# A change to a kernel

A Trainium2 kernel in raw Bass. Each change is traced through the code before it is run; then its result is given, and at the end why.

## The inputs

From the reference program:

~~~python
D_MODEL = 1024
BATCH = 1
SEQ = 256
DEPTH = 2
SC_GROUPS = 8
SC_WIDTH = 512
SC_WIDTH_CONV = 3
CF_GROUPS = 8
CF_WIDTH = 512
CF_WIDTH_CONV = 31
EV_IN = 3 * SC_WIDTH + 2 * CF_WIDTH
EV_OUT_IN = SC_WIDTH + CF_WIDTH
LRU_HEADS = 8
LRU_WIDTH = 512
LRU_BLOCK = LRU_WIDTH // LRU_HEADS
LRU_CONV = 4
LRU_C = 8.0
DIL_PATTERNS = ((128, 1), (512, 4), (2048, 16))
N_DIL_GROUPS = len(DIL_PATTERNS)
DIL_HEADS = 4
DIL_HEAD_DIM = 64
DIL_OUT = DIL_HEADS * DIL_HEAD_DIM
DIL_QKV = N_DIL_GROUPS * DIL_OUT
ATTN_BLOCK = 128
OD_IN = 2 * LRU_WIDTH + 3 * DIL_QKV
OD_OUT_IN = LRU_WIDTH + DIL_OUT
D_FF = 2816
FFN_CONV = 3
N_EVEN = (DEPTH + 1) // 2
N_ODD = DEPTH // 2
EPS = 1e-6
N_HEADS = 8
HEAD_DIM = 128
N_KV_HEADS = 2
Q_PER_KV = N_HEADS // N_KV_HEADS
ATTN_WIDTH = N_HEADS * HEAD_DIM
KV_WIDTH = N_KV_HEADS * HEAD_DIM
IDX_HEADS = 8
IDX_DIM = 64
TOPK_MAX = 256
Q_BLOCK = 128
ROPE_THETA = 500000.0
ROPE_FRACTION = 4
SSD_EXPAND = 2
SSD_INNER = SSD_EXPAND * D_MODEL
SSD_GROUPS = 4
def setup_inputs(seed=0):
    out = dict(first_inputs(seed))
    for name, value in second_inputs(seed + 1).items():
        if name != "x":
            out[name + "_2"] = value
    return out
def setup_inputs(seed=0):
    import zlib
    import numpy as np
    out = dict(_drawn_inputs(seed))
    spreads = {}
    factors = {'ev_cf_conv_b': 2.984,
     'ev_cf_ln_b': 5.711,
     'od_lru_ba': 8.0,
     'od_lru_bx': 8.0,
     'od_q_norm_g': 7.817,
     'od_k_norm_g': 8.0,
     'ffn_conv_b': 5.003,
     'norm_mix_w_2': 2.769,
     'ssd_conv_b_2': 7.348,
     'ssd_norm_w_2': 5.156,
     'norm_ffn_w_2': 3.585,
     'ffn_conv_b_2': 7.187,
     'norm_final_w_2': 8.061,
     'ssd_d_2': 4.177}
    for name, (base, spread) in spreads.items():
        noise = np.random.default_rng([zlib.crc32(name.encode()), seed]).standard_normal(out[name].shape)
        drawn = base * np.exp(spread * noise) if base else spread * noise
        out[name] = __import__('jax').numpy.asarray(drawn.astype(out[name].dtype))
    for name, factor in factors.items():
        out[name] = (out[name] * factor).astype(out[name].dtype)
    return out
~~~

## The kernel

This version passes the check below. Parts that the changes do not touch are left out, as marked.

~~~python
from contextlib import ExitStack
import numpy as np
import concourse.bass as bass
from concourse import mybir
F32 = mybir.dt.float32
F32R = mybir.dt.float32r
ALU = mybir.AluOpType
ACT = mybir.ActivationFunctionType
AX_X = mybir.AxisListType.X
P = 128
T = 256
D = 1024
# ... lines 13 to 98 left out
        self.bank, self.use = number % RING, number // RING
# ... lines 100 to 134 left out
def build(nc, dram):
    ctx = ExitStack()
    with ctx:
        def sb(name, shape, dtype=F32):
            return ctx.enter_context(nc.sbuf_tensor(name, shape, dtype))
# ... lines 140 to 171 left out
        s.hid_split = sem("hid_split")
# ... lines 173 to 251 left out
        s.da_p = sem("da_p")
        s.da_tr = sem("da_tr")
        s.da_pt = sem("da_pt")
        s.da_pv = sem("da_pv")
        s.da_out = sem("da_out")
        s.xt_tr = sem("xt_tr")
        s.xt_copied = sem("xt_copied")
        s.a_exp = sem("a_exp")
        s.cum_hi = sem("cum_hi")
        s.cum_lo = sem("cum_lo")
        s.ident_r = sem("ident_r")
        s.ssd_cb = sem("ssd_cb")
        s.ssd_cbm = sem("ssd_cbm")
        s.ssd_abc = sem("ssd_abc")
        s.ssd_seg = sem("ssd_seg")
        s.ssd_exp = sem("ssd_exp")
        s.ssd_m = sem("ssd_m")
        s.ssd_y = sem("ssd_y")
        s.ssd_raw = sem("ssd_raw")
        s.ssd_ydone = sem("ssd_ydone")
        s.bn_sq = sem("bn_sq")
        s.bn_pre = sem("bn_pre")
        s.bn_sum = sem("bn_sum")
        s.bn_std = sem("bn_std")
        s.bn_chain = sem("bn_chain")
        s.ps_chain = sem("ps_chain")
        s.final = sem("final")
        s.out_written = sem("out_written")
        s.w_landed = [[sem(f"w_landed{i}_{half}") for half in range(2)] for i in range(WSLOTS)]
        s.bank_free = [sem(f"bank_free{i}") for i in range(RING)]
        x = sb("x", [P, DC, T])
        h_hi = sb("h_hi", [P, DC, T], F32R)
        h_lo = sb("h_lo", [P, DC, T], F32R)
        sq = sb("sq", [P, DC, T])
        hid_hi = sb("hid_hi", [P, KC, T], F32R)
        hid_lo = sb("hid_lo", [P, KC, T], F32R)
        w_raw = [sb(f"w_raw{i}", [P, 2, HALF]) for i in range(WSLOTS)]
        w_hi = [sb(f"w_hi{i}", [P, 2, HALF], F32R) for i in range(WSLOTS)]
        w_lo = [sb(f"w_lo{i}", [P, 2, HALF], F32R) for i in range(WSLOTS)]
        arena_at = nc.sbuf_base + -nc.sbuf_base % 32
        arena = sb("arena", [P, 74 * T])
        hid_hi_far, hid_lo_far = [nc.alloc_sbuf_tensor_at(f"hid_{part}_far", [P, HID - KC, T], F32R, offset=arena_at + (44 + 6 * i) * T * 4)
                   for i, part in enumerate(("hi", "lo"))]
        sets = ((h_hi, h_lo), (hid_hi, hid_lo))
        def raw_set(layer):
            return sets[layer % 2]
        def scaled_set(layer):
            return sets[1 - layer % 2]
        def norm_set(n):
            return scaled_set(n // 2) if n % 2 else raw_set(n // 2)
        def hid_parts(layer, c, n=1):
            (hi, lo), at = (raw_set(layer), c) if c < KC else ((hid_hi_far, hid_lo_far), c - KC)
            return hi[:, at:at + n, :], lo[:, at:at + n, :]
        par = sb("par", [P, NPARAM, 1])
        cst = sb("cst", [P, NCONST])
        std = sb("std", [P, 2, 2 * T])
        eps = sb("eps", [P, 1])
        acc = sb("acc", [P, 2, 2, T])
        sil = std[:, :, T:2 * T]
        score = arena[:, 57 * T:65 * T].rearrange("p (b n) -> p b n", b=2)
        cum_parts = sb("cum_parts", [P, T], F32R)
        ident_r = sb("ident_r", [P, SH], F32R)
        dt_tok_sb = sb("dt_tok_sb", [P, 4 * SH])
        dt_tok = dt_tok_sb[:, :].rearrange("p (i t h) -> p i t h", i=2, t=2)
        small = sb("small", [P, 64])
        sqf = sq[:, :, :].rearrange("p c t -> p (c t)")
        lin = [psum(f"lin{i}", [P, 2, T]) for i in range(RING)]
        stat = psum("stat", [P, 2 * T])
        logit = psum("logit", [P, 4, T])
        tr = psum("tr", [P, 2 * T])
        def cut(at, chunks):
            return arena[:, at * T:(at + chunks) * T].rearrange("p (c t) -> p c t", t=T)
        gx_first, gx = cut(10, 8), cut(0, 8)
        def gained(n):
            return gx if n else gx_first
        def normed_f32(c):
            return sq[:, c, :] if c < DC // 2 else logit[:, c - DC // 2, :]
# ... lines 329 to 334 stand in the diff
        cf_acc, sc_c, sc_x, diff, sc_acc = (cut(10 + 4 * i, 4) for i in range(5))
        cf_diag = arena[:, 44 * T:44 * T + CF_TAPS * P].rearrange("p (k n) -> p k n", n=P)
        cf_sig = acc[:, :, :, :].rearrange("p b c t -> p (b c) t")
        CF_ORDER = (3, 2, 0, 1)
        lru_xc, lru_gate, lru_r, lru_i, lru_a, lru_th, lru_m, lru_hs = (cut(4 * i, 4) for i in range(8))
        qn, kn = cut(32, 6), cut(38, 6)
        vt = arena[:, 44 * T:50 * T].rearrange("p (t n) -> p t n", t=2)
        qk_sq = cut(50, 4).rearrange("p (b c) t -> p b (c t)", b=2)
        pt1 = (sqf[:, 0:6 * P], arena[:, 54 * T:57 * T])
        gate_w = arena[:, 65 * T:69 * T].rearrange("p (c n) -> p c n", n=P)
        dil = arena[:, 69 * T:69 * T + NDIL]
        q2, k2, v2, qi2, ki2 = cut(0, 8), cut(8, 2), cut(10, 2), cut(12, 4), cut(57, 2)
        xbc = cut(17, XBC_CH)
        zs = cut(41, XCH)
        ix_rel = zs.rearrange("p (b c) t -> p b c t", b=4)
        xtok = [[arena[:, at * T:(at + 2) * T] for at in tile_at] for tile_at in ((12, 14, 8, 10), (57, 59, 61, 63))]
        gates = arena[:, 17 * T:33 * T].rearrange("p (m g t) -> p m g t", g=2, t=T)
        merged = cut(57, 8)
        ix_sc, ix_w = cut(65, 1), cut(66, 2)
        sel = cut(69, 2)
        dtb = cut(71, 3)
        m_buf = arena[:, 0:6 * T].rearrange("p (b c) -> p b c", b=4)
        cbm = arena[:, 6 * T:6 * T + T + P]
        dscr = sq[:, 4:8, :]
        da_score = (sq[:, 4:8, :], cut(65, 4))
        seg = sqf[:, 0:3 * T].rearrange("p (b c) -> p b c", b=2)
        seg_e = sqf[:, 3 * T:6 * T].rearrange("p (b c) -> p b c", b=2)
        y_raw = sq[:, 6:8, :]
        ident = cst[:, CCOL["ident"]:CCOL["ident"] + P]
        def const(name, n=P):
            return cst[:, CCOL[name]:CCOL[name] + n]
        def pcol(name, n=0):
            return par[:, PCOL[name] + n, :]
        def pcol2(l, name, n=0):
            return par[:, P_FIRST + PCOL2[name] + l * P_LAYER + n, :]
        def slab_at(stage, n, l=None):
            return Slab(s, AT[stage] + n if l is None else AT2[stage] + l * PER_LAYER + n)
        def slabs(stage, body, l=None):
            for n in range(COUNT[stage]):
                body(slab_at(stage, n, l), n, n % RING)
        at_bank = [lin[slab_at("od_out", n).bank] for n in (2, 3)]
        XT_ORDER = ((1, 0), (0, 0), (1, 1), (0, 1), (1, 2), (1, 3), (0, 2), (0, 3))
        def split_lo(eng, slab, half):
            if slab is None:
                return
            slab.wait_hi(eng, half)
            part = slice(0, slab.width)
            eng.tensor_tensor(w_lo[slab.slot][:, half, part], w_raw[slab.slot][:, half, part],
                              w_hi[slab.slot][:, half, part].bitcast(F32), ALU.subtract).then_inc(s.w_lo[half], 1)
        def take_over(eng, stage, half, l=None):
            eng.wait_ge(s.w_lo[half], slab_at(stage, 0, l).number + SPLIT_AHEAD)
        def lo_part(eng, lo, whole, hi):
            return eng.tensor_tensor(lo, whole, hi.bitcast(F32), ALU.subtract)
        MERGED = (8, 9, 10, 11, 12, 13, 0, 1)
        ffn_number = {"0": 0, "1": 1}
        def stage_ffn(f, l):
            return ("", FC * (2 + l)) if l is not None else (str(f), FC * ffn_number[str(f)])
        def stage_released(eng, stage, l=None):
            for n in range(max(0, COUNT[stage] - RING), COUNT[stage]):
                slab_at(stage, n, l).wait_released(eng)
        block = ctx.enter_context(nc.Block())
        @block.sync
        def _(sp):
            def stream(stage, l=None):
                def body(slab, n, j):
                    at = n if l is None else l * COUNT[stage] + n
                    part = slice(0, slab.width)
                    for half in range(2):
                        slab.wait_raw_free(sp, half)
                        sp.dma_start(w_raw[slab.slot][:, half, part], dram[stage][at, :, half, part])\
                            .then_inc(s.w_landed[slab.slot][half], 16)
                slabs(stage, body, l)
            for j in range(4):
                sp.dma_start(x[:, 2 * j:2 * j + 2, :], dram["x"][:, 2 * j:2 * j + 2, :]).then_inc(s.x_loaded[j], 16)
            for stage, _n in FIRST:
                stream(stage)
            for l in range(2):
                for stage, _n in SECOND:
                    stream(stage, l)
            for half in range(2):
                sp.wait_ge(s.final, half + 1)
                part = slice(half * DC // 2, (half + 1) * DC // 2)
                sp.dma_start(dram["result"][:, part, :], sq[:, part, :]).then_inc(s.out_written, 16)
            sp.wait_ge(s.out_written, 32)
        @block.gpsimd
        def _(pool):
            def norm_lo(n, chunks):
                hi, lo = norm_set(n)
                for c in chunks:
                    pool.wait_ge(s.h_hi, DC * n + c + 1)
                    pool.wait_ge(s.h_f32, DC * n + c + 1)
                    lo_part(pool, lo[:, c, :], gained(n)[:, c, :], hi[:, c, :]).then_inc(s.h_lo_p, 1)
            def scaled_lo(layer):
                hi, lo = scaled_set(layer)
                for c in range(DC // 2):
                    pool.wait_ge(s.n_hi, DC * layer + c + 1)
                    pool.wait_ge(s.n_f32, DC * layer + c + 1)
                    lo_part(pool, lo[:, c, :], normed_f32(c), hi[:, c, :]).then_inc(s.n_lo_p, 1)
            def add_squares(n, j):
                pool.wait_ge(s.norm_sq, 4 * n + j + 1)
                if j == 2:
                    pool.wait_ge(s.norm_pre, 2 * n + 1)
                pool.tensor_tensor(sq[:, 0:2, :], sq[:, 0:2, :], sq[:, 2 * j:2 * j + 2, :], ALU.add).then_inc(s.norm_pre, 1)
            def residual(stage, n, l=None):
                for k in range(COUNT[stage]):
                    j = k - (COUNT[stage] - 4)
                    split_lo(pool, slab_at(stage, k, l).ahead(SPLIT_AHEAD), 0)
                    if j in (0, 1) and n < 8:
                        norm_lo(n, (2 * j, 2 * j + 1))
                    if j == 2:
                        add_squares(n, 1)
                        add_squares(n, 2)
            def opening(stage, layer, l=None):
                take_over(pool, stage, 1, l)
                for n in range(COUNT[stage]):
                    split_lo(pool, slab_at(stage, n, l).ahead(SPLIT_AHEAD), 0)
                    split_lo(pool, slab_at(stage, n, l).ahead(SPLIT_AHEAD), 1)
                    if n == 0:
                        scaled_lo(layer)
            def weights(stage, l=None, both=False):
                def body(slab, n, j):
                    split_lo(pool, slab.ahead(SPLIT_AHEAD), 0)
                    if both:
                        split_lo(pool, slab.ahead(SPLIT_AHEAD), 1)
                if both:
                    take_over(pool, stage, 1, l)
                slabs(stage, body, l)
            def ffn(f, n, l=None):
                sfx, base = stage_ffn(f, l)
                layer = n // 2 - 1
                def up(off):
                    def body(slab, n, j):
                        hi, lo = hid_parts(layer, n)
                        pool.wait_ge(s.hid_hi, base + off + n + 1)
                        lo_part(pool, lo, prod[:, j % 2:j % 2 + 1, :], hi).then_inc(s.hid_split, 1)
                    return body
                slabs("upA" + sfx, up(0), l)
# ... lines 472 to 477 stand in the diff
            nc.gpsimd.memset(u_pad[:, :, 0:CF_TAPS - 1], 0.0)
            nc.gpsimd.memset(t_pad[:, :, 0:SC_TAPS - 1], 0.0).then_inc(s.pads, 1)
            for b in range(2):
                nc.gpsimd.memset(prod[:, b, :], 0.0).then_inc(s.hid_split, 1)
            norm_lo(0, range(DC // 2))
            for n in range(SPLIT_AHEAD):
                split_lo(pool, Slab(s, n), 0)
            add_squares(0, 1)
            add_squares(0, 2)
            opening("ev_cf", 0)
            for stage in ("ev_sc", "ev_b"):
                weights(stage, both=True)
            residual("ev_out", 1)
            ffn(0, 2)
            opening("od_lru", 1)
            weights("od_qk", both=True)
            weights("od_v", both=True)
            residual("od_out", 3)
            ffn(1, 4)
            for l in range(2):
                opening("kidtwi", 2 + l, l)
                weights("qi", l, both=True)
                for stage in ("k", "q", "v"):
                    weights(stage, l)
                def paired_weights(slab, n, j):
                    later = slab.ahead(SPLIT_AHEAD)
                    later.wait_split(pool, 1)
                    split_lo(pool, later, 0)
                slabs("xbc", paired_weights, l)
                for u in range(4):
                    split_lo(pool, slab_at("z", 2 * u, l).ahead(SPLIT_AHEAD), 0)
                    split_lo(pool, slab_at("z", 2 * u + 1, l).ahead(SPLIT_AHEAD), 0)
                    t, kv = u // 2, u % 2
                    out = (slice(None), slice(kv * QPK, (kv + 1) * QPK), slice(t * P, t * P + P))
                    raw = acc[:, u % 2, :, :].rearrange("p c (a b) -> p (c a) b", b=P)
                    pool.wait_ge(s.da_out, 4 * l + u + 1)
                    a_hi, a_lo = raw_set(2 + l)
                    pool.tensor_copy(a_hi[out], raw).then_inc(s.a_hi, 1)
                    pool.wait_ge(s.a_hi, 4 * l + u + 1)
                    lo_part(pool, a_lo[out], raw, a_hi[out]).then_inc(s.a_lo, 1)
                def ssd_gate(c, j):
                    pool.wait_ge(s.ssd_raw, XCH * l + c + 1)
                    pool.tensor_tensor(zs[:, c, :], y_raw[:, j % 2, :], zs[:, c, :], ALU.mult).then_inc(s.ssd_ydone, 1)
                def gates_weights(slab, n, j):
                    if n >= 1:
                        ssd_gate(2 * n - 1, 1)
                    ssd_gate(2 * n, 0)
                    split_lo(pool, slab.ahead(SPLIT_AHEAD), 0)
                slabs("gates", gates_weights, l)
                def bn_add(g):
                    pool.wait_ge(s.bn_sq, SG * l + g + 1)
                    at = 4 * (g % 2)
                    pool.tensor_tensor(sq[:, at:at + 2, :], sq[:, at:at + 2, :], sq[:, at + 2:at + 4, :], ALU.add)\
                        .then_inc(s.bn_pre, 1)
                bn_add(0)
                bn_add(1)
                for g in range(SG):
                    split_lo(pool, slab_at("pa", g, l).ahead(SPLIT_AHEAD), 0)
                    if g + 2 < SG:
                        bn_add(g + 2)
                weights("ps", l)
                residual("out", 5 + 2 * l, l)
                ffn(None, 6 + 2 * l, l)
        @block.tensor
        def _(pe):
            def passes(out, lhs, rhs, first, last):
                nc.tensor.matmul(out, lhs[0], rhs[0], start=first, stop=False)
                nc.tensor.matmul(out, lhs[0], rhs[1], start=False, stop=False)
                return nc.tensor.matmul(out, lhs[1], rhs[0], start=False, stop=last)
            def h_op(layer):
                return [tuple(part[:, c, :] for part in scaled_set(layer)) for c in range(DC)]
            def raw_op(layer):
                return [tuple(part[:, c, :] for part in raw_set(layer)) for c in range(DC)]
            def hid_op(layer, chunks=range(KC)):
                return [tuple(part[:, 0, :] for part in hid_parts(layer, c)) for c in chunks]
            def tile_of(slab, half, k):
                part = slice(k * P, (k + 1) * P)
# ... lines 555 to 590 left out
            def products(stage, rhs, l=None, waits=no_waits):
                slabs(stage, lambda slab, n, j: slab_products(slab, rhs, waits if n == 0 else no_waits), l)
            def norm_mean(n):
                for k in (0, 1, 6, 7):
                    if k == 0:
                        pe.wait_ge(s.norm_pre, 2 * n + 2)
                    if k == 6:
                        pe.wait_ge(s.norm_sq, 4 * n + 4)
                    mm = nc.tensor.matmul(stat[:, 0:T], const("mean1024"), sq[:, k, :], start=(k == 0), stop=(k == DC - 1))
                mm.then_inc(s.norm_sum, 1)
            def late_products(slab, rhs, early, wait_chunk):
                slab.wait_bank_free(pe)
                for half in range(2):
                    slab.wait_split(pe, half)
                for part in (range(early), range(early, len(rhs))):
                    late_part(slab, rhs, part, len(rhs) - 1, wait_chunk)
            def late_part(slab, rhs, chunks, last, wait_chunk, halves=(0, 1)):
                for half in halves:
                    for k in chunks:
                        if half == 0:
                            wait_chunk(k)
                        mm = passes(lin[slab.bank][:, half, :], tile_of(slab, half, k), rhs[k],
                                    k == 0 and half == 0, k == last and half == 1)
                    if last in chunks:
                        mm.then_inc(s.lin_done, 1)
            def closing(slab_list, rhs, n, waits=no_waits):
                for j, slab in enumerate(slab_list):
                    slab_products(slab, rhs, waits if j == 0 else no_waits)
                if n is not None:
                    norm_mean(n)
            def normed(n):
                def wait_hi(k):
                    pe.wait_ge(s.h_hi, DC * n + k + 1)
                def wait_lo(k):
                    half = DC // 2
                    if k < half:
                        pe.wait_ge(s.h_lo_p, half * n + k + 1)
                    else:
                        pe.wait_ge(s.h_lo_v, half * n + k - half + 1)
                return wait_hi, wait_lo
            def gained_products(slab, operand, n):
                wait_hi, wait_lo = normed(n)
                def wait_chunk(c):
                    wait_hi(c)
                    wait_lo(c)
                late_products(slab, operand, DC - 2, wait_chunk)
                if n == 0:
                    pe.wait_ge(s.loaded, 32)
                norm_mean(n)
            def scaled(layer):
                def wait_hi(k):
                    pe.wait_ge(s.n_hi, DC * layer + k + 1)
                def wait_lo(k):
                    half = DC // 2
                    if k < half:
                        pe.wait_ge(s.n_lo_p, half * layer + k + 1)
                    else:
                        pe.wait_ge(s.n_lo_v, half * layer + k - half + 1)
                return wait_hi, wait_lo
            def ffn(f, n, l=None):
                sfx, base = stage_ffn(f, l)
                ups = 2 + base
                layer = n // 2
                def up(slab, k, j):
                    if k >= 1:
                        slab_products(slab, h_op(layer))
                    else:
                        gained_products(slab, h_op(layer), n)
                slabs("upA" + sfx, up, l)
                def group(g, stage, at):
                    c0, chunks = DOWN_GROUPS[g]
                    rhs = hid_op(layer, [c % HID for c in range(c0, c0 + chunks)])
                    return [slab_at(stage + sfx, at + j, l) for j in range(4)], rhs, \
                        (lambda k: pe.wait_ge(s.hid_split, ups + c0 + k + 1), None)
                slab_list, rhs, waits = group(0, "dnA", 0)
                for j, slab in enumerate(slab_list):
                    slab_products(slab, rhs, waits if j == 0 else no_waits)
                products("upB" + sfx, h_op(layer), l)
                slab_list, rhs, waits = group(1, "dnB", 0)
                for j, slab in enumerate(slab_list):
# ... lines 671 to 676 stand in the diff
                slab_products(slab_at("ev_cf", n), h_op(0), scaled(0) if n == 2 else no_waits)
            def cf_products(taps):
                for k in taps:
                    pe.wait_ge(s.cf_diag, k + 1)
                    mm = nc.tensor.matmul(tr[:, 0:T], cf_diag[:, k, :], u_pad[:, CF_DVE, k:k + T],
                                          start=(k == 0), stop=(k == CF_TAPS - 1))
                if CF_TAPS - 1 in taps:
                    mm.then_inc(s.cf_pe, 1)
            for n in range(COUNT["ev_sc"]):
                slab_products(slab_at("ev_sc", n), h_op(0))
                if n == 0:
                    slab_at("ev_cf", CF_DVE).wait_released(pe)
                cf_products(range(8 * n, min(8 * n + 8, CF_TAPS)))
            products("ev_b", h_op(0))
            pe.wait_ge(s.loaded_later, 64)
            for i, c in enumerate(CF_ORDER):
                pe.wait_ge(s.cf_out, i + 1)
                mm = nc.tensor.matmul(stat[:, 0:T], const("mean512"), cf_acc[:, c, :], start=(i == 0), stop=(i == NC4 - 1))
            mm.then_inc(s.ln_mean, 1)
            for k in range(NC4):
                if k % 2 == 0:
                    pe.wait_ge(s.ln_sq, k // 2 + 1)
                mm = nc.tensor.matmul(tr[:, 0:T], const("mean512"), sq[:, k, :],
                                      start=(k == 0), stop=(k == NC4 - 1))
            mm.then_inc(s.ln_var, 1)
            def wait_mixed(k):
                if k < NC4:
                    pe.wait_ge(s.y_sc_lo, 1)
                else:
                    pe.wait_ge(s.u_lo, k - NC4 + 1)
            ev_out = [slab_at("ev_out", j) for j in range(4)]
            for slab in ev_out[0:2]:
                slab.wait_bank_free(pe)
                for half in range(2):
                    slab.wait_split(pe, half)
                late_part(slab, hid_op(0), range(NC4), KC - 1, wait_mixed)
            for slab in ev_out[0:2]:
                late_part(slab, hid_op(0), range(NC4, KC), KC - 1, wait_mixed)
            closing(ev_out[2:4], hid_op(0), None)
            ffn(0, 1)
            gained_products(slab_at("od_lru", 0), raw_op(1), 2)
            slab_products(slab_at("od_lru", 1), raw_op(1))
            for n in (2, 3):
                slab_products(slab_at("od_lru", n), h_op(1), scaled(1) if n == 2 else no_waits)
            def qk_mean(n):
                pe.wait_ge(s.qk_sq, n + 1)
                if n >= 1:
                    pe.wait_ge(s.qk_std, n)
                nc.tensor.matmul(stat[:, :], const("mean64"), qk_sq[:, n % 2, :],
                                 start=True, stop=True).then_inc(s.qk_sum, 1)
            def lru_gate(i):
                for c in range(NC4):
                    mm = nc.tensor.matmul(logit[:, c, :], gate_w[:, i * NC4 + c, :], lru_xc[:, c, :], start=True, stop=True)
                mm.then_inc(s.lru_gates, 1)
            for n in range(COUNT["od_qk"]):
                slab_products(slab_at("od_qk", n), h_op(1))
                if n >= 1:
                    qk_mean(n - 1)
                if n == 1:
                    stage_released(pe, "od_lru")
                    pe.wait_ge(s.lru_first, 2)
                    lru_gate(0)
                if n == 3:
                    pe.wait_ge(s.lru_r, 1)
                    lru_gate(1)
            out_0, out_operand, OUT_LAST = slab_at("od_out", 0), hid_op(1, range(6)), 5
            def wait_out_chunk(k):
                pe.wait_ge(s.lru_y_lo if k < NC4 else s.att_lo, 1)
            def at_logits(u):
                head, t = u // 2, u % 2
                lo = 64 * (head % 2)
                if u >= 1:
                    pe.wait_ge(s.at_masked, u)
                for g in range(DIL_G):
                    c = (g * DIL_H + head) // 2
                    mm = nc.tensor.matmul(logit[:, g, 0:(t + 1) * P], qn[lo:lo + 64, c, t * P:t * P + P],
                                          kn[lo:lo + 64, c, 0:(t + 1) * P], start=True, stop=True)
# ... lines 754 to 763 left out
            for u in range(2 * DIL_H):
# ... lines 765 to 779 left out
                for b in range(nb):
                    where = tr[:, b * P:b * P + P] if b < 4 else stat[:, T + (b - 4) * P:T + (b - 3) * P]
# ... lines 782 to 797 left out
            def layer(l):
                operand, raw = h_op(2 + l), raw_op(2 + l)
                gained_products(slab_at("kidtwi", 0, l), raw, 4 + 2 * l)
                def index_products(b):
# ... lines 802 to 806 left out
                    for i in range(4):
                        head = 4 * half + i
                        mm = nc.tensor.matmul(logit[:, 2 * (i % 2) + i // 2, 0:(t + 1) * P],
# ... lines 810 to 816 left out
                for t in range(2):
                    mm = nc.tensor.transpose(tr[:, t * IH:(t + 1) * IH], dscr[WI_AT:WI_AT + IH, 2, t * P:t * P + P],
# ... lines 819 to 824 left out
                def da_logits(u):
                    t, kv = u // 2, u % 2
                    n = (t + 1) * P
                    for i in range(QPK):
                        mm = nc.tensor.matmul(logit[:, i, 0:n], q2[:, kv * QPK + i, t * P:t * P + P],
                                              k2[:, kv, 0:n], start=True, stop=True)
                    mm.then_inc(s.da_logits, 1)
                def dt_by_token():
                    pe.wait_ge(s.dt_chain, DT_LINKS * (l + 1))
                    pe.wait_ge(s.wi_copied, l + 1)
                    for i, row in enumerate((0, 2)):
                        for t in range(2):
                            mm = nc.tensor.transpose(tr[:, (2 * i + t) * SH:(2 * i + t + 1) * SH],
# ... lines 838 to 850 left out
                    if b == 0:
                        pe.wait_ge(s.xbc_silu, 12 * (l + 1))
                    else:
                        pe.wait_ge(s.xt_copied, 8 * l + b)
                    for i in range(4):
                        mm = nc.tensor.transpose(stat[:, i * P:i * P + P], xbc[:, 4 * quarter + i, t * P:t * P + P], ident)
                    mm.then_inc(s.xt_tr, 1)
                for u in range(4):
                    t, kv = u // 2, u % 2
                    if u < 3:
                        pe.wait_ge(s.da_masked, 4 * l + u + 1)
                        da_logits(u + 1)
                    pe.wait_ge(s.da_p, 4 * l + u + 1)
                    if u == 0:
                        pe.wait_ge(s.dt_tok, l + 1)
                    else:
                        pe.wait_ge(s.da_out, 4 * l + u)
                    if t == 1:
                        pe.wait_ge(s.xt_copied, 8 * l + 2 * u)
                    for st in range(t + 1):
                        for i in range(QPK):
                            mm = nc.tensor.transpose((tr, stat)[st][:, i * P:i * P + P],
                                                     da_score[u % 2][:, i, st * P:st * P + P], ident)
                    mm.then_inc(s.da_tr, 1)
                    slab_products(slab_at("z", 2 * u, l), operand)
                    pe.wait_ge(s.da_pt, 6 * l + (1, 2, 4, 6)[u])
                    for st in range(t + 1):
                        mm = nc.tensor.matmul(tr[:, :], v2[:, st, kv * P:kv * P + P], pt[:, st, 0:4 * P],
                                              start=(st == 0), stop=(st == t))
                    mm.then_inc(s.da_pv, 1)
                    by_token(2 * u)
                    slab_products(slab_at("z", 2 * u + 1, l), operand)
                    by_token(2 * u + 1)
                def running_sums(c):
                    if c >= 2:
                        pe.wait_ge(s.ssd_seg, SH * l + 2 * c - 2)
                    for i in range(2):
                        head = ident_r[:, 2 * c + i:2 * c + i + 1].to_broadcast([P, P])
                        mm = nc.tensor.matmul(logit[:, 2 * (c % 2) + i, :], head, cum_parts[:, :], start=True, stop=True)
                    mm.then_inc(s.ssd_abc, 1)
                pe.wait_ge(s.ident_r, 1)
                pe.wait_ge(s.cum_lo, l + 1)
                running_sums(0)
                pe.wait_ge(s.da_out, 4 * l + 4)
                for c in range(XCH):
                    where = (tr, stat)[c % 2]
                    def bank_read():
                        if c >= 2:
                            pe.wait_ge(s.ssd_raw, XCH * l + c - 1)
                    if c % 4 == 0:
                        g = c // 4
                        bank_read()
                        nc.tensor.matmul(where[:, 0:T], xbc[:, XCH + g, 0:P], xbc[:, XCH + SG + g, :],
                                         start=True, stop=True)
                        nc.tensor.matmul(where[:, T:T + P], xbc[:, XCH + g, P:T], xbc[:, XCH + SG + g, P:T],
                                         start=True, stop=True).then_inc(s.ssd_cb, 1)
                    if c + 1 < XCH:
                        running_sums(c + 1)
                    if c % 2 == 0:
                        slab_products(slab_at("gates", c // 2, l), operand)
                    if c == 0:
                        pe.wait_ge(s.xt_copied, 8 * l + 8)
                    bank_read()
                    pe.wait_ge(s.ssd_m, SH * l + 2 * c + 2)
                    for t, (to, of) in enumerate(((slice(0, T), slice(0, T)), (slice(P, T), slice(T, T + P)))):
                        for head in (2 * c, 2 * c + 1):
                            lo = 64 * (head % 2)
                            by_tok = xtok[t][head // 8][:, head % 8 * 64:head % 8 * 64 + 64]
                            mm = nc.tensor.matmul(where[lo:lo + 64, to], by_tok, m_buf[:, head % 4, of],
                                                  start=(t == 0), stop=(t == 1))
                    mm.then_inc(s.ssd_y, 1)
                pe.wait_ge(s.a_lo, 4 * (l + 1))
                for g in range(SG):
                    slab_products(slab_at("pa", g, l), raw)
                    pe.wait_ge(s.bn_pre, SG * l + g + 1)
                    for k in range(2):
# ... lines 927 to 932 stand in the diff
                                  if n % 4 == 0 else no_waits)
                late_products(slab_at("out", 0, l), hid_op(2 + l, MERGED), DC - 2,
                              lambda k: pe.wait_ge(s.merged_lo, 4 * l + k // 2 + 1))
                closing([slab_at("out", j, l) for j in range(1, 4)], hid_op(2 + l, MERGED), None)
                ffn(None, 5 + 2 * l, l)
            for l in range(2):
                layer(l)
        @block.scalar
        def _(act):
            def weights_hi(slab):
                if slab is None:
                    return
                part = slice(0, slab.width)
                for half in range(2):
                    slab.wait_landed(act, half)
                    slab.wait_used(act, half)
                    nc.scalar.activation(w_hi[slab.slot][:, half, part], w_raw[slab.slot][:, half, part], ACT.Copy)\
                        .then_inc(s.w_hi, 1)
            def done(slab):
                slab.wait_done(act)
                weights_hi(slab.ahead(ROUND_AHEAD))
            def square(j):
                nc.scalar.activation(sq[:, 2 * j:2 * j + 2, :], x[:, 2 * j:2 * j + 2, :], ACT.Square).then_inc(s.norm_sq, 1)
            def root_table():
                nc.scalar.activation(small[:, 63:64], eps[:, :], ACT.Sqrt)
            def norm_root(n):
                act.wait_ge(s.norm_sum, n + 1)
                nc.scalar.activation(std[:, 0, 0:T], stat[:, 0:T], ACT.Sqrt, bias=eps[:, :]).then_inc(s.norm_std, 1)
            def scaled(layer):
                for c in range(DC):
                    written = c if c < DC // 2 else c | 1
                    act.wait_ge(s.n_f32, DC * layer + written + 1)
                    nc.scalar.activation(scaled_set(layer)[0][:, c, :], normed_f32(c), ACT.Copy).then_inc(s.n_hi, 1)
            def residual(stage, n, gain=None, l=None):
                first = COUNT[stage] - 4
                for k in range(COUNT[stage]):
                    slab, j = slab_at(stage, k, l), k - first
                    if j < 2 or (j == 2 and gain is not None):
                        done(slab)
                    if j >= 0:
                        slab.wait_released(act)
                        if gain is not None:
                            for out, ready in ((norm_set(n)[0], s.h_hi), (gx, s.h_f32)):
                                for c in (2 * j, 2 * j + 1):
                                    nc.scalar.activation(out[:, c, :], x[:, c, :], ACT.Identity, scale=gain(c)).then_inc(ready, 1)
                        square(j)
                    if j == 2 and gain is None:
                        done(slab)
                    if j == 2:
                        root_table()
                if gain is None:
                    norm_root(n)
                    done(slab)
                else:
                    done(slab)
                    norm_root(n)
            def ffn(f, n, gain, l=None, beside_dn=None):
                sfx, base = stage_ffn(f, l)
                def hid_round(c):
                    act.wait_ge(s.ffn_prod, base + c + 1)
                    hi, lo = hid_parts(n // 2 - 1, c % HID)
                    nc.scalar.activation(hi, prod[:, c % HID % 2:c % HID % 2 + 1, :], ACT.Copy).then_inc(s.hid_hi, 1)
                def up(off):
                    def body(slab, n, j):
                        b = j % 2
                        c = off + n
                        slab.wait_released(act)
                        if l is None:
                            nc.scalar.activation(acc[:, b, 0, :], zz[:, j, 0, :], ACT.Identity,
                                                 bias=pcol(f"fb{f}", c), scale=pcol(f"fw{f}", 2 * FC + c)).then_inc(s.ffn_t0, 1)
                        else:
                            for i in range(2):
                                ins = nc.scalar.activation(acc[:, b, i, :], zz[:, j, i, :], ACT.Identity,
                                                           bias=pcol2(l, "fb", i * FC + c),
                                                           scale=pcol2(l, "fw", 2 * 2 * FC + i * FC + c))
                            ins.then_inc(s.ffn2_t0, 1)
                        if n >= 1:
# ... lines 1010 to 1081 left out
            for c in CF_ORDER:
# ... lines 1083 to 1088 left out
                nc.scalar.activation(cf_acc[:, c, :], logit[:, c, :] if c < CF_DVE else tr[:, 0:T], ACT.Identity,
# ... lines 1090 to 1097 left out
            nc.scalar.activation(std[:, 0, 0:T], tr[:, 0:T], ACT.Sqrt, bias=eps[:, :]).then_inc(s.ln_std, 1)
# ... lines 1099 to 1129 left out
            for n in range(COUNT["od_qk"]):
                qk_square(slab_at("od_qk", n), n, n % RING)
                if n == 2:
                    act.wait_ge(s.lru_gates, 1)
                    for c in range(NC4):
                        ins = nc.scalar.activation(lru_r[:, c, :], logit[:, c, :], ACT.Sigmoid, bias=pcol("lru_ba", c))
                    ins.then_inc(s.lru_r, 1)
                if n == 4:
                    act.wait_ge(s.lru_gates, 2)
                    for c in range(NC4):
                        ins = nc.scalar.activation(lru_i[:, c, :], logit[:, c, :], ACT.Sigmoid, bias=pcol("lru_bx", c))
# ... lines 1141 to 1167 left out
            for u in range(2 * DIL_H):
# ... lines 1169 to 1173 left out
                ins = nc.scalar.activation(pt1[u % 2][:, 0:first], tr[:, 0:first], ACT.Copy)
# ... lines 1175 to 1191 left out
            def layer(l):
# ... lines 1193 to 1200 left out
                def rectified(b):
                    n = (b // 2 + 1) * P
                    act.wait_ge(s.ix_mm, 4 * l + b + 1)
                    nc.scalar.activation(ix_rel[:, b, :, 0:n], logit[:, :, 0:n], ACT.Relu).then_inc(s.ix_rel, 1)
# ... lines 1205 to 1207 left out
                nc.scalar.activation(small[:, 42:58], tr[:, 0:2 * IH], ACT.Copy).then_inc(s.wi_copied, 1)
# ... lines 1209 to 1224 left out
                def xbc_conv(slab, n, j):
# ... lines 1226 to 1229 left out
                    if n == 3:
                        act.wait_ge(s.dt_tr, l + 1)
                        nc.scalar.activation(dt_tok_sb[:, :], tr[:, 0:4 * SH], ACT.Copy).then_inc(s.dt_tok, 1)
# ... lines 1233 to 1249 left out
                for u in range(4):
                    t = u // 2
                    act.wait_ge(s.da_tr, 4 * l + u + 1)
                    for st in range(t + 1):
                        nc.scalar.activation(pt[:, st, 0:4 * P], (tr, stat)[st][:, :], ACT.Copy).then_inc(s.da_pt, 1)
# ... lines 1255 to 1262 left out
                    nc.scalar.activation(acc[:, u % 2, :, :], tr[:, :], ACT.Copy).then_inc(s.da_out, 1)
# ... lines 1264 to 1292 left out
                for g in range(SG):
# ... lines 1294 to 1297 left out
                    nc.scalar.activation(std[:, g % 2, 0:T], (tr, stat)[g % 2][:, 0:T], ACT.Sqrt, bias=eps[:, :])\
# ... lines 1299 to 1321 left out
        def _(dve):
# ... lines 1323 to 1412 left out
            def ffn(f, n, l=None, beside_dn=None):
                sfx, base = stage_ffn(f, l)
                def up(off):
                    def body(slab, n, j):
# ... lines 1417 to 1438 left out
                        dve.wait_ge(s.hid_split, base + c + 1)
# ... lines 1440 to 1470 left out
            def cf_tap(c, k):
                w = pcol("cf_w", k * NC4 + c)
                if k == 0:
# ... lines 1474 to 1477 left out
                    ins = ts(logit[:, c, :], u_pad[:, c, 0:T], w, None, ALU.mult)
                else:
                    dve.wait_ge(s.cf_tap[c], k)
                    ins = stt(logit[:, c, :], u_pad[:, c, k:k + T], w, logit[:, c, :], ALU.mult, ALU.add)
# ... lines 1482 to 1570 left out
            def at_mask(u):
# ... lines 1572 to 1577 left out
                stt(sc3, logit[:, 0:DIL_G, 0:n], DIL_D ** -0.5,
# ... lines 1579 to 1609 left out
            def layer(l):
# ... lines 1611 to 1630 left out
                def tables(which):
                    return [const(f"{f}_{which}", T).unsqueeze(1).to_broadcast([P, 2, T]) for f in ("cos", "sin")]
# ... lines 1633 to 1697 left out
                def da_mask(u):
# ... lines 1699 to 1704 left out
                    for i in range(QPK):
                        ins = stt(sc4[:, i, :], logit[:, i, 0:n], HD ** -0.5, sel[:, t, 0:n], ALU.mult, ALU.add)
# ... lines 1707 to 1758 left out
                def ssd_seg(c, j, i):
                    head = 2 * c + i
                    dve.wait_ge(s.ssd_abc, XCH * l + c + 1)
                    for t, (lo, n) in enumerate(((0, T), (T, P))):
                        ins = ts(seg[:, i, lo:lo + n], logit[:, 2 * (j % 2) + i, T - n:T], dt_tok[:, 1, t, head:head + 1],
# ... lines 1764 to 1770 left out
                def ssd_out(c, j):
# ... lines 1772 to 1774 left out
                    stt(y_raw[:, j % 2, :], xbc[:, c, :], pcol2(l, "ssd_d", c), (tr, stat)[j % 2][:, 0:T],
                        ALU.mult, ALU.add).then_inc(s.ssd_raw, 1)
                def ssd_group(g, first):
                    dve.wait_ge(s.ssd_cb, SG * l + g + 1)
                    tt(cbm[:, 0:T], tr[:, 0:T], const("tril", T + P)[:, 0:T], ALU.mult)
                    tt(cbm[:, T:T + P], tr[:, T:T + P], const("tril", T + P)[:, T:], ALU.mult).then_inc(s.ssd_cbm, 1)
# ... lines 1781 to 1853 left out
def constants():
    c = np.zeros((P, NCONST), np.float32)
    dil = np.zeros((P, NDIL), np.float32)
# ... lines 1857 to 1862 left out
    for name, dim, bases in (("attn", HD, (0,)), ("idx", ID, (0, 32))):
# ... lines 1864 to 1867 left out
        cos, sin = np.ones((P, T), np.float32), np.zeros((P, T), np.float32)
# ... lines 1869 to 1882 left out
    after = (k >= q).astype(np.float32)
# ... lines 1884 to 1923 left out
def kernel(**inputs):
# ... lines 1925 to 1939 left out
        both = np.concatenate([i["ffn_w_gate"][f], i["ffn_w_up"][f]], axis=1)
# ... lines 1941 to 1944 left out
    stages = {name: [] for name, _ in SECOND}
    for l in range(2):
# ... lines 1947 to 1951 left out
        stages["kidtwi"].append(slab_of(np.concatenate([w, np.zeros((D, unused), np.float32)], axis=1),
# ... lines 1953 to 1983 left out
    gate_w = np.zeros((P, 2 * NC4, P), np.float32)
# ... lines 1985 to 1996 left out
~~~

## The check

Each version is built for the chip and then run in the instruction-level simulator with its race detector on. The run must end, and the outputs must be finite and agree with the reference within bounds. A version can fail by a data race, a semaphore race, a deadlock, NaN or inf, wrong values, a read of memory that it has not written, or a refusal by the build. The simulator fills memory that was never written with NaN and refuses most reads of bytes that still belong to an earlier tile. The race detector takes semaphore waits and drains, with what follows from them, as order. Queue order serves between TensorE's matmuls and transposes, except in the row-tile case below; on another engine it does not order a compute instruction's write after an earlier compute instruction's read, whatever the distance. It also counts as data races, when nothing orders them, two engines on one PSUM bank and 32-partition quadrant, reads included; two matmuls from different row tiles of one tiling mode into one bank and quadrant; and two Pool instructions in which different Q7 cores both read or both write the same 16 partitions, the cores being counted from each operand's start partition. A wait on an engine's compute instruction covers its earlier compute instructions. Most reads of SBUF or PSUM bytes last written under another tensor's name are refused, padding included.

## Change 1, to the kernel above

~~~diff
--- before.py
+++ after.py
@@ -329,6 +329,7 @@
         first_two = logit[:, :, :].rearrange("p (n h) t -> p n h t", h=2)
         zz = cut(36, 8).rearrange("p (b c) t -> p b c t", b=4)
         prod = cut(34, 2)
+        zeros = sb("zeros", [P, T])[:, :]
         pt = sq[:, 0:4, :].rearrange("p (b c) t -> p b (c t)", b=2)
         u_pad = arena[:, 0:NC4 * (T + 30)].rearrange("p (c t) -> p c t", c=NC4)
         t_pad = arena[:, 5 * T:5 * T + NC4 * (T + 2)].rearrange("p (c t) -> p c t", c=NC4)
@@ -472,6 +473,7 @@
                 slabs("upB" + sfx, up(UP_A), l)
                 take_over(pool, "dnB" + sfx, 0, l)
                 residual("dnB" + sfx, n, l)
+            nc.gpsimd.memset(zeros, 0.0)
             nc.gpsimd.memset(eps[:, :], EPS)
             nc.gpsimd.memset(cum_parts[:, :].bitcast(F32), 0.0)
             nc.gpsimd.memset(ident_r[:, :].bitcast(F32), 0.0)
@@ -671,6 +673,11 @@
                     slab_products(slab, rhs, waits if j == 0 else no_waits)
                 slab_list, rhs, waits = group(2, "dnB", 4)
                 closing(slab_list, rhs, n + 1 if n == 7 else None, waits)
+            def warming(products):
+                pe.wait_ge(s.hid_split, 2)
+                for _ in range(products):
+                    nc.tensor.matmul(tr[:, 0:T], zeros[:, 0:P], zeros, start=True, stop=True)
+            warming(24)
             gained_products(slab_at("ev_cf", 0), raw_op(0), 0)
             slab_products(slab_at("ev_cf", 1), raw_op(0))
             for n in (2, 3):
@@ -927,6 +934,7 @@
                         mm = nc.tensor.matmul((tr, stat)[g % 2][:, 0:T], const("mean512"),
                                               sq[:, 4 * (g % 2) + k, :], start=(k == 0), stop=(k == 1))
                     mm.then_inc(s.bn_sum, 1)
+                warming(8)
                 for n in range(8):
                     slab_products(slab_at("ps", n, l), (operand, raw)[n // 4],
                                   (lambda k: pe.wait_ge(s.bn_lo, SG * l + 2 * (n // 4) + k // 4 + 1), None)
~~~

### Trace

1. The hunks in order.
   - Hunk 1: new SBUF tensor `zeros`, `[P, T]` F32, 1024 bytes per partition, allocated after `arena`.
   - Hunk 2: Pool gains `memset(zeros, 0.0)` ahead of the `eps` memset.
   - Hunk 3: PE gains `warming(products)`, which waits `hid_split >= 2` and then issues matmuls into `tr[:, 0:T]`; `warming(24)` runs before the first `ev_cf` slab.
   - Hunk 4: `warming(8)` in each layer, between the `pa` loop and the `ps` slabs, into the same `tr` bank.

2. Space: does the extra 1 KiB displace anything? `arena_at` is computed before `arena`, and `zeros` comes after it, so `hid_hi_far` and `hid_lo_far` keep their place. `WSLOTS`, `NPARAM` and `NCONST` are left out, so the total cannot be formed; the growth is small.

3. Operand legality: `zeros[:, 0:P]` is a 128×128 F32 stationary operand and `zeros` a 128×256 F32 moving one. The output is 256 fp32 values, 1024 bytes, inside one 2 KiB bank. The widths match those of `const("mean1024")` against `sq[:, k, :]`. All 128 rows are used, so no row tiles differ. These operands close as legal.

4. First write of `zeros`: is it ordered before PE reads it? Pool issues `memset(zeros)`, then later the two `memset(prod[:, b, :], 0.0).then_inc(s.hid_split, 1)`. The later printed increments of that semaphore are Pool's too, in `ffn`, far behind `opening("ev_cf", 0)`. The value 2 therefore means both `prod` memsets finished, and a wait on an engine's compute instruction covers its earlier compute instructions. The bytes are zero under their own name before the first matmul.

5. `warming(24)` on `tr`: who else holds the bank then? The next printed TensorE use is `cf_products`, with `start=(k == 0)`. The Trainium skill's PSUM page says matmuls complete in program order and that the first flag clears the bits of the bank. ACT reads `tr` in the `cf_acc` step, and `cf_pe` is raised only after the taps. No printed reader precedes it. The 24 results are overwritten.

6. `warming(8)`: what does `tr` hold there? With SG = 4, the `pa` loop puts `g = 0, 2` in `tr` and `g = 1, 3` in `stat`. Each trip increments `bn_sum`: for l = 0 the values are 1, 2, 3, 4. ACT reads them with `activation(std[:, g % 2, 0:T], (tr, stat)[g % 2][:, 0:T], ACT.Sqrt, ...)`. The last read of `tr` is the one for `g = 2`, which needs `bn_sum` 3.

7. Question: has PE waited for that read before `warming(8)`? Between `bn_sum` 3 and the new matmuls, PE runs `slab_products(pa 3)`, `wait_ge(s.bn_pre, 4)`, two matmuls into `stat`, and `wait_ge(s.hid_split, 2)`. The last has been true since the start.

8. Could `bn_pre` 4 imply it? It is Pool's `bn_add(3)`, issued in trip g = 1 after `bn_sq` 4. Those squares go into `sq` chunks 4 to 7, which g = 1 used, so they need `bn_sum` 2, not the root of g = 2. Pool's two-ahead pattern (`bn_add(g + 2)`) matches squares made two groups ahead. The ACT lines around the root, 1294 to 1297, and the code that makes the squares are left out; nothing printed puts root 2 before square 3.

9. Could `pa` 3's own waits imply it? They concern its weight parts and its `lin` bank. The weights are rounded `ROUND_AHEAD` slabs ahead by ACT and split `SPLIT_AHEAD` ahead by Pool and VectorE; the bank was used by a slab RING earlier. Neither names the g = 2 root. The first `bn_lo` wait sits inside `ps` slab 0, after `warming(8)`.

10. Elapsed time: `pa` 3 takes PE a while, so ACT has probably finished root 2 and the values may come out right. That is not an order by semaphore. TensorE's write and ScalarE's read are in one bank and all four quadrants, on the same bytes; the skill's PSUM page counts such a pair as a collision unless a semaphore guards it.

11. Second layer: `warming(8)` repeats with root 2 at `bn_sum` 7 and the same missing wait. In the old code `tr` was not touched again by PE until the next layer's index transposes.

12. Weighing: the opening `warming(24)` closes by step 4, and space stays unknown but growth is small. The one unguarded access is the `warming(8)` write to `tr` against ACT's square root of g = 2, present on every schedule in both layers. The forecast is a data race on the `tr` bank; the left-out ACT lines are the remaining doubt.

Verdict before the run: it fails with a data race (chance of passing: 12 in 100).

### Result

The version failed with a data race.

~~~text
PsumBankConflict: PSUM bank conflict (core 0): PE WRITE(tr) and the earlier Activation READ(tr) both use PSUM bank 7, partitions 0-31, and nothing orders them: the earlier instruction is Activation instruction #812 and engine PE is only synchronized with Activation instructions through #808.
Prior Instruction I-18858 : ACT Activation wait:S[bn_chain]>=2 out=[dt.float32@std_set:[[1024, 128], [1, 256]]] in=[dt.float32@tr_set:[[512, 128], [1, 256]], dt.float32@eps_set:[[1, 128], [1, 1]], 1, 0] func=ActivationFunctionType.Sqrt  update:S[bn_std]++1
Current Instruction I-9856 :  PE Matmult wait:S[hid_split]>=2 out=[dt.float32@tr_set:[[512, 128], [1, 256]]] in=[dt.float32@zeros_set:[[256, 128], [1, 256]], dt.float32@zeros_set:[[256, 128], [1, 128]]] start_tensor_calc=True stop_tensor_calc=True tile_size=(128, 128) tile_position=(0, 0) 
~~~

## Trying a fix

Step 7 found it: Activation #812, the `tr` square root that updates `bn_std`, lies beyond PE's synchronization through #808, and `hid_split>=2` adds nothing. Before `warming(8)`, PE needs `bn_std` at `SG * l + 3`; `stat` would meet root 3 instead. `warming(24)` has no such reader.

~~~diff
--- before.py
+++ after.py
@@ -935,4 +935,5 @@
                                               sq[:, 4 * (g % 2) + k, :], start=(k == 0), stop=(k == 1))
                     mm.then_inc(s.bn_sum, 1)
+                pe.wait_ge(s.bn_std, SG * l + 3)
                 warming(8)
                 for n in range(8):
~~~

The wait counts root 2 at 3 and 7, so ACT has finished reading `tr` before PE writes it. The root 3 increment follows on the same engine. The new risks are a deadlock, if left-out ACT or DVE lines make root 2 need a `ps` product, and a wrong count, if `bn_std` is raised elsewhere. Both look unlikely: the message shows one increment per root, and its inputs come from earlier `pa` trips. Chance of passing: 90 in 100.

The patched version passed the check.

The pass confirms that `bn_std` at `SG * l + 3` orders root 2 before `warming(8)` in both layers; the patched version was not run on a chip. This cures the fault. All 40 dummy products stay, 24 at the start and eight in each of the two layers; the eight in each layer no longer overlap root 2. That each root raises `bn_std` once rested on one shown increment and left-out lines. Calling `warming(8)` after `ps` slab 4, behind `bn_lo`, would likely also do.

## Why change 1 failed

The deciding rule is the check's: two engines on one PSUM bank and quadrant need order. The PSUM page agrees: the hardware does not arbitrate, and a collision raises an error and gives wrong data. Before the change, the next printed use of `tr` by PE after layer 0's root 2 was in layer 1, behind the `bn_lo` waits of the `ps` slabs, which likely cover the root. The hazard is real on a chip, and zeros written early would also spoil the mean; whether timing lets it happen is not run.

The trace in hindsight. The forecast was right. Steps 6 and 7 decided it and hold. Recounted: `bn_sum` 3 for `g = 2` in layer 0 and 7 in layer 1, `bn_add(3)` in trip `g = 1`. Steps 8 and 9 rested partly on left-out ACT lines, and the failing run settles that these give no order. Step 10's guess that ACT has probably finished is not run. Step 2's space doubt is settled, as the patched version passed with the same `zeros`.

To carry over. When dummy matmuls are added into a shared PSUM bank, find the last read or write of that bank by each other engine and the wait on TensorE that covers it; a wait met since the start of the kernel orders nothing that came later.
